# A change to a kernel

A Trainium2 kernel in Tile for eight cores. Each change is traced through the code before it is run; then its result is given, and at the end why.

## The inputs

From the reference program:

~~~python
D_MODEL = 1024
BATCH = 1
SEQ = 1024
DEPTH = 1
D_MIX = 2 * D_MODEL
SSD_WIDTH = D_MIX // 2
SSD_HEAD_DIM = 64
SSD_HEADS = SSD_WIDTH // SSD_HEAD_DIM
SSD_GROUPS = 2
SSD_HPG = SSD_HEADS // SSD_GROUPS
SSD_STATE = 128
CONV_WIDTH = 4
RET_WIDTH = D_MIX - SSD_WIDTH
RET_HEADS = 8
RET_V_DIM = RET_WIDTH // RET_HEADS
RET_QK_DIM = RET_V_DIM // 2
CHUNK = 128
D_FF = -(-8 * D_MODEL // (3 * 256)) * 256
ROPE_BASE = 10000.0
EPS = 1e-6
DT_MIN = 0.001
DT_MAX = 0.1
BC_WIDTH = SSD_GROUPS * SSD_STATE
CONV_CH = SSD_WIDTH + 2 * BC_WIDTH
QK_WIDTH = RET_HEADS * RET_QK_DIM
PROJ_SIZES = [SSD_WIDTH, CONV_CH, SSD_HEADS, QK_WIDTH, QK_WIDTH, RET_WIDTH, RET_WIDTH]
PROJ_SPLITS = [int(s) for s in np.cumsum(PROJ_SIZES)[:-1]]
D_PROJ = sum(PROJ_SIZES)
kernel_name = "hybrid_ssd_retention_parallel_heads"
_first_inputs = setup_float32
_narrow_inputs = setup_float32
~~~

The reference program's inputs, by name, type and shape, before any split over the cores:

~~~text
x: bfloat16 [1, 1024, 1024]
norm1_w: bfloat16 [1, 1024]
w_in: bfloat16 [1, 1024, 5648]
conv_w: bfloat16 [1, 4, 1536]
conv_b: bfloat16 [1, 1536]
dt_bias: bfloat16 [1, 16]
a_log: bfloat16 [1, 16]
d_skip: bfloat16 [1, 16]
ssd_norm_w: bfloat16 [1, 1024]
ret_norm_w: bfloat16 [1, 1024]
w_out: bfloat16 [1, 2048, 1024]
norm2_w: bfloat16 [1, 1024]
w_gate: bfloat16 [1, 1024, 2816]
w_up: bfloat16 [1, 1024, 2816]
w_down: bfloat16 [1, 2816, 1024]
final_norm_w: bfloat16 [1024]
~~~

## The kernel

This version passes the check below.

~~~python
import math
import numpy as np
import ml_dtypes
import concourse.bass as bass
import concourse.tile as tile
from concourse import mybir
from concourse.kernels.custom_comms.mesh import (
    tile_mesh_allgather_device,
    tile_mesh_alltoall_device,
)
from contextlib import ExitStack
BF = mybir.dt.bfloat16
F32 = mybir.dt.float32
ACT = mybir.ActivationFunctionType
ALU = mybir.AluOpType
GROUPS = [list(range(8))]
D = 1024
S = 1024
FF = 2816
EPS = 1e-6
NPRE = 5
def input_shard_spec():
    return {}
def _bf(a):
    return np.ascontiguousarray(np.asarray(a, dtype=np.float32).astype(ml_dtypes.bfloat16))
def _constants():
    f = np.float32
    c = {}
    c["ident"] = _bf(np.eye(128))
    perm = np.zeros((128, 128), f)
    for b in (0, 64):
        for m in range(32):
            perm[b + m + 32, b + m] = -1.0
            perm[b + m, b + m + 32] = 1.0
    c["perm"] = _bf(perm)
    half = 32
    inv = (10000.0 ** (-np.arange(half, dtype=np.float64) / half))
    ang = np.arange(S, dtype=np.float64)[None, :] * inv[:, None]
    cos = np.tile(np.cos(ang), (4, 1))
    sin = np.tile(np.sin(ang), (4, 1))
    cos[64:] *= 0.125
    sin[64:] *= 0.125
    c["cos"] = _bf(cos)
    c["sin"] = _bf(sin)
    lg = np.log1p(-np.exp2(-5.0 - np.arange(8, dtype=np.float64)))
    pos = np.arange(128, dtype=np.float64)
    diff = pos[None, :] - pos[:, None]
    mask = np.where(diff[None] >= 0, np.exp(np.maximum(diff, 0)[None] * lg[:, None, None]), 0.0)
    qd = np.exp((pos + 1)[None, :] * lg[:, None])
    qdb = np.broadcast_to(qd[:, None, :], (8, 128, 128))
    c["rethead"] = _bf(np.concatenate([mask, qdb], axis=2).reshape(1024, 256))
    kd = np.exp((127 - pos)[None, :] * lg[:, None])
    cd = np.broadcast_to(np.exp(128 * lg)[:, None], (8, 128))
    c["retsc"] = np.ascontiguousarray(np.stack([kd, cd], axis=2).astype(f).reshape(1024, 2))
    c["negmask"] = _bf(np.where(diff >= 0, 0.0, -30000.0))
    c["tri"] = np.where(diff >= 0, 1.0, 0.0).astype(f)
    sel = np.zeros((96, 32), f)
    for r in range(96):
        if r % 32 < 16:
            sel[r, r % 32] = 1.0
            sel[r, 16 + r % 32] = -1.0
    c["sel"] = _bf(sel)
    return c
def kernel(tc, ins, outs):
    nc = tc.nc
    pid = nc.partition_id()
    cst = {k: nc.inline_tensor(v, name="c_" + k) for k, v in _constants().items()}
    x_d = ins["x"][0]
    win = ins["w_in"][0].rearrange("(k p) n -> p k n", p=128)
    blk = pid // 2
    half = pid % 2
    grp = pid // 4
    es = ExitStack()
    with es:
        es.enter_context(nc.allow_non_contiguous_dma(reason="params"))
        wp = es.enter_context(tc.tile_pool(name="wp", bufs=1))
        fp = es.enter_context(tc.tile_pool(name="ffw", bufs=NPRE))
        ps = es.enter_context(tc.tile_pool(name="ps", bufs=6, space=bass.MemoryType.PSUM))
        pt = es.enter_context(tc.tile_pool(name="pt", bufs=2, space=bass.MemoryType.PSUM))
        sb = es.enter_context(tc.tile_pool(name="sb", bufs=1))
        rot = es.enter_context(tc.tile_pool(name="rot", bufs=2))
        es.enter_context(tc.manual_schedule())
        def T(shape, dt, name, tag=None):
            return sb.tile(shape, dt, name=name, tag=tag or name)
        def pst(name="p"):
            return ps.tile([128, 512], F32, name=name, tag="p")
        def ptt(name="t"):
            return pt.tile([128, 1024], BF, name=name, tag="t")
        def warm(n):
            p = pt.tile([128, 512], F32, name="warm", tag="t")
            for i in range(n):
                nc.tensor.matmul(p[:], ones[:], ones[:].unsqueeze(1).broadcast_to([128, 4, 128]), start=True, stop=True)
        def load_w(eng, w, off, n, o=0):
            eng.dma_start(w[:, :, o : o + n], win[:, :, bass.ds(off, n)])
        def table(eng, name, shape, dt, src):
            t = T(shape, dt, name)
            eng.dma_start(t[:], src)
            return t
        def col(name):
            return ins[name].rearrange("a c -> c a")
        def lane(name):
            return ins[name][0].rearrange("(k p) -> p k", p=128)
        xo = table(nc.sync, "xo", [128, D], BF, x_d[bass.ds(pid * 128, 128), :])
        ident = table(nc.sync, "ident", [128, 128], BF, cst["ident"][:, :])
        n1 = table(nc.sync, "n1", [128, 8], BF, lane("norm1_w"))
        wbc = T([128, 8, 128], BF, "wbc")
        wx = T([128, 8, 128], BF, "wx")
        wv = T([128, 8, 130], BF, "wv")
        wqk = T([128, 8, 128], BF, "wqk")
        wz = T([128, 8, 128], BF, "wz")
        wg_ = T([128, 8, 128], BF, "wgr")
        load_w(nc.sync, wbc, blk * 128 + 2048, 128)
        load_w(nc.scalar, wv, pid * 128 + 3600, 128)
        load_w(nc.scalar, wv, pid * 2 + 2560, 2, 128)
        cw = T([128, 2, 4], BF, "cw")
        cb = T([128, 2], BF, "cb")
        cwd = ins["conv_w"][0].rearrange("k c -> c k")
        for i, off in enumerate([pid * 128, blk * 128 + 1024]):
            nc.gpsimd.dma_start(cw[:, i, :], cwd[bass.ds(off, 128), :])
            nc.gpsimd.dma_start(cb[:, i : i + 1], col("conv_b")[bass.ds(off, 128), :])
        dtb = table(nc.gpsimd, "dtb", [128, 2], BF, ins["dt_bias"][0:1, bass.ds(pid * 2, 2)].broadcast_to([128, 2]))
        alog = table(nc.gpsimd, "alog", [128, 2], BF, ins["a_log"][0:1, bass.ds(pid * 2, 2)].broadcast_to([128, 2]))
        def gate(t):
            nc.vector.memset(t, 0.0)
        mhalf = T([128, 1], F32, "mhalf")
        nc.gpsimd.memset(mhalf[:], -0.5)
        nc.scalar.preload_act_table_set("silu_and_others")
        epst = T([128, 1], F32, "epst")
        nc.vector.memset(epst[:], EPS)
        ones = T([128, 128], BF, "ones")
        nc.vector.memset(ones[:], 1.0)
        onesf = T([128, 128], F32, "onesf")
        nc.vector.memset(onesf[:], 1.0)
        hTh = [T([128, 9, 4, 128], BF, f"hT{i}") for i in range(2)]
        for i in range(2):
            nc.vector.memset(hTh[i][:, 0, :, 125:128], 0.0)
        def rms_pow(ss):
            ms = rot.tile([128, 1], F32, name="ms")
            nc.vector.tensor_scalar(ms[:], ss[:, 0:1], ss[:, 1:2], EPS, op0=ALU.add, op1=ALU.add)
            r = rot.tile([128, 1], F32, name="r")
            nc.gpsimd.tensor_tensor(r[:], ms[:], mhalf[:], op=ALU.pow)
            return r
        def sq_act(src, ss):
            junk = rot.tile([128, 512], BF, name="junk")
            nc.scalar.activation(junk[:], src, ACT.Square, scale=1.0 / 32, accum_out=ss)
        def sq_dve(src, ss):
            junk = rot.tile([128, 512], BF, name="junk2", tag="ta")
            nc.vector.scalar_tensor_tensor(junk[:], src, 1.0 / D, src, op0=ALU.mult, op1=ALU.mult, accum_out=ss)
        warm(11)
        ss = rot.tile([128, 2], F32, name="ss")
        sq_act(xo[:, 0:512], ss[:, 0:1])
        sq_dve(xo[:, 512:1024], ss[:, 1:2])
        r = rms_pow(ss)
        xn = T([128, D], BF, "xn", "L")
        nc.vector.tensor_scalar(xn[:, 0:512], xo[:, 0:512], r[:], None, op0=ALU.mult)
        nc.scalar.mul(xn[:, 512:1024], xo[:, 512:1024], r[:])
        hown = [T([128, 4, 128], BF, f"hown{i}") for i in range(2)]
        cc1 = ExitStack()
        cc = cc1.enter_context(tc.collective(replica_groups=GROUPS, shared_outs=[hTh[0][:], hTh[1][:]], sems=4))
        waits = []
        for i in range(4):
            p = ptt()
            for k in range(2):
                ch = i * 2 + k
                nc.tensor.transpose(p[:, k * 128 : (k + 1) * 128], xn[:, ch * 128 : (ch + 1) * 128], ident[:])
            k0 = (i % 2) * 2
            own = hown[i // 2][:, k0 : k0 + 2, :]
            nc.vector.tensor_tensor(
                own,
                p[:, 0:256].rearrange("p (k t) -> p k t", k=2),
                n1[:, i * 2 : i * 2 + 2].unsqueeze(2).broadcast_to([128, 2, 128]),
                op=ALU.mult,
            )
            dst = hTh[i // 2][:, 1:9, k0 : k0 + 2, :]
            inc = cc.remote_dma_broadcast_einops(
                dst.rearrange("p r k t -> p r (k t)"),
                own.rearrange("p k t -> p (k t)"),
                remote_sem=cc.sems[i],
                repeat="R p f -> S p R f",
            )
            waits.append((cc.sems[i], inc, dst))
        for sem, inc, dst in waits:
            cc.wait_inc(sem, inc, acquire=[dst])
        cc1.close()
        warm(10)
        cwf = T([128, 2, 4], F32, "cwf")
        nc.vector.tensor_copy(cwf[:], cw[:])
        cbf = T([128, 2], F32, "cbf")
        nc.vector.tensor_copy(cbf[:], cb[:])
        dg = T([128, 2, 4, 128], BF, "dg")
        for i in (1, 0):
            for k in range(4):
                nc.vector.tensor_scalar(dg[:, i, k, :], ident[:], cwf[:, i, k : k + 1], None, op0=ALU.mult)
        vm = T([128, 8], F32, "vm")
        nc.vector.tensor_reduce(vm[:], wv[:, :, 0:128], axis=mybir.AxisListType.X, op=ALU.add)
        nc.vector.tensor_scalar(vm[:], vm[:], 1.0 / 128, None, op0=ALU.mult)
        for k in range(8):
            nc.vector.tensor_scalar(wv[:, k, 0:128], wv[:, k, 0:128], vm[:, k : k + 1], None, op0=ALU.subtract)
        gate(wqk[0:1, 0, 0:1])
        load_w(nc.sync, wqk, pid * 64 + 2576, 64)
        load_w(nc.sync, wqk, pid * 64 + 3088, 64, 64)
        dsk = T([128, 1], BF, "dsk")
        for h in range(2):
            nc.sync.dma_start(
                dsk[h * 64 : (h + 1) * 64, :], col("d_skip")[bass.ds(pid * 2 + h, 1), :].broadcast_to([64, 1])
            )
        perm = table(nc.sync, "perm", [128, 128], BF, cst["perm"][:, :])
        cosT = table(nc.sync, "cosT", [128, S], BF, cst["cos"][:, :])
        sinT = table(nc.sync, "sinT", [128, S], BF, cst["sin"][:, :])
        tri = table(nc.sync, "tri", [128, 128], F32, cst["tri"][:, :])
        sel = table(nc.sync, "sel", [96, 32], BF, cst["sel"][:, :])
        negm = table(nc.sync, "negm", [128, 128], BF, cst["negmask"][:, :])
        rh = table(nc.sync, "rh", [128, 256], BF, cst["rethead"][bass.ds(pid * 128, 128), :])
        rs = table(nc.sync, "rs", [128, 2], F32, cst["retsc"][bass.ds(pid * 128, 128), :])
        load_w(nc.sync, wx, pid * 128 + 1024, 128)
        def htok(k, lo, n):
            return hTh[k // 4][:, 1 + lo : 1 + lo + n, k % 4, :]
        def proj(w, hf):
            p = pst()
            for k in range(8):
                nc.tensor.matmul(p[:], w[:, k, :], htok(k, hf * 4, 4), start=(k == 0), stop=(k == 7))
            return p
        ubc = T([128, 3 + 512], BF, "ubc")
        v = T([128, 8, 128], BF, "v")
        dtr = T([128, 8, 2], F32, "dtr")
        pm = pst()
        ph = pst()
        pvs = [pst() for c in range(4)]
        for kk in (range(0, 2), range(2, 4), range(4, 6), range(6, 8)):
            for k in kk:
                nc.tensor.matmul(
                    pm[:], wbc[:, k, :], hTh[k // 4][:, bass.ds(half * 4 + 1, 4), k % 4, :], start=(k == 0), stop=(k == 7)
                )
            for k in kk:
                nc.tensor.matmul(
                    ph[:, 0:3], wbc[:, k, :], hTh[k // 4][:, bass.ds(half * 4, 1), k % 4, 125:128], start=(k == 0), stop=(k == 7)
                )
            for c in range(4):
                for k in kk:
                    nc.tensor.matmul(pvs[c][:, 0:130], htok(k, c, 1), wv[:, k, :], start=(k == 0), stop=(k == 7))
        nc.vector.tensor_copy(ubc[:, 3:], pm[:])
        nc.vector.tensor_copy(ubc[:, 0:3], ph[:, 0:3])
        for c in range(4):
            nc.scalar.copy(v[:, c, :], pvs[c][:, 0:128])
            nc.vector.tensor_copy(dtr[:, c, :], pvs[c][:, 128:130])
        def vproj(c):
            p = pst()
            for j in range(2):
                for k in range(8):
                    nc.tensor.matmul(
                        p[:, j * 130 : (j + 1) * 130], htok(k, c + j, 1), wv[:, k, :], start=(k == 0), stop=(k == 7)
                    )
            pv = p[:, 0:260].rearrange("p (j n) -> p j n", j=2)
            nc.scalar.copy(v[:, c : c + 2, :], pv[:, :, 0:128])
            nc.vector.tensor_copy(dtr[:, c : c + 2, :], pv[:, :, 128:130])
        bco = T([128, 512], BF, "bco")
        p = pst()
        for k in range(4):
            nc.tensor.matmul(p[:], dg[:, 1, k, :], ubc[:, k : k + 512], start=(k == 0), stop=(k == 3))
        nc.scalar.activation(bco[:], p[:], ACT.Silu, bias=cbf[:, 1:2])
        ebc = T([128, 8, 512], BF, "ebc")
        tile_mesh_allgather_device(tc, ebc[:], bco[:], "R p f -> S p R f", replica_groups=GROUPS)
        vproj(4)
        vproj(6)
        gate(wz[0:1, 0, 0:1])
        load_w(nc.sync, wz, pid * 128, 128)
        load_w(nc.sync, wg_, pid * 128 + 4624, 128)
        rnw = table(nc.sync, "rnw", [128, 1], BF, col("ret_norm_w")[bass.ds(pid * 128, 128), :])
        snw = table(nc.sync, "snw", [128, 8], BF, lane("ssd_norm_w"))
        n2 = table(nc.sync, "n2", [128, 8], BF, lane("norm2_w"))
        fnw = table(nc.sync, "fnw", [128, D], BF, ins["final_norm_w"][:].unsqueeze(0).broadcast_to([128, D]))
        wo = wp.tile([128, 16, D], BF, name="wo")
        wod = ins["w_out"][0].rearrange("(k p) n -> p k n", p=128)
        wgd = ins["w_gate"][0].rearrange("(k p) n -> p k n", p=128)
        wud = ins["w_up"][0].rearrange("(k p) n -> p k n", p=128)
        wdd = ins["w_down"][0].rearrange("(k p) n -> p k n", p=128)
        fw = {}
        def ffn_loads(g, tags=None):
            if tags:
                fgu = T([128, 2, 8, 256], BF, f"fgu{g}", tags[0])
                fg, fu = fgu[:, 0], fgu[:, 1]
                fd = T([128, 2, D], BF, f"fd{g}", tags[1])[:]
            else:
                fg = fp.tile([128, 8, 256], BF, name="fg")[:]
                fu = fp.tile([128, 8, 256], BF, name="fu")[:]
                fd = fp.tile([128, 2, D], BF, name="fd")[:]
            fw[g] = (fg, fu, fd)
            return [
                (fg, wgd[:, :, g * 256 : (g + 1) * 256]),
                (fu, wud[:, :, g * 256 : (g + 1) * 256]),
                (fd, wdd[:, 2 * g : 2 * g + 2, :]),
            ]
        pending = [(wo[:, k : k + 4, :], wod[:, k : k + 4, :]) for k in (0, 4, 8, 12)]
        for g in range(NPRE):
            pending += ffn_loads(g)
        def release(n):
            todo = pending[:n]
            del pending[:n]
            if todo:
                gate(todo[0][0][0:1, 0, 0:1])
            for dst, src in todo:
                nc.sync.dma_start(dst, src)
        nc.vector.tensor_tensor(dtr[:], dtr[:], dtb[:].unsqueeze(1).broadcast_to([128, 8, 2]), op=ALU.add)
        nc.scalar.preload_act_table_set("natural_log_exp_and_others")
        aneg = T([128, 2], F32, "aneg")
        nc.scalar.activation(aneg[:], alog[:], ACT.Exp)
        ab = T([128, 8, 2], F32, "ab")
        nc.scalar.activation(ab[:], dtr[:], ACT.Abs)
        nc.scalar.activation(ab[:], ab[:], ACT.Exp, scale=-1.0)
        nc.scalar.activation(ab[:], ab[:], ACT.Ln, bias=1.0)
        qk = T([128, S], BF, "qk")
        for hf in range(2):
            p = proj(wqk, hf)
            nc.scalar.copy(qk[:, hf * 512 : (hf + 1) * 512], p[:])
        ux = T([128, 3 + S], BF, "ux")
        cX = T([128, S], BF, "cX")
        nc.vector.memset(ux[:, 0:3], 0.0)
        dt = T([128, 8, 2], F32, "dt")
        nc.vector.scalar_tensor_tensor(dt[:], dtr[:], 0.0, ab[:], op0=ALU.max, op1=ALU.add)
        dta = T([128, 16], F32, "dta")
        nc.vector.scalar_tensor_tensor(
            dta[:].rearrange("p (c h) -> p c h", h=2),
            dt[:],
            -1.0,
            aneg[:].unsqueeze(1).broadcast_to([128, 8, 2]),
            op0=ALU.mult,
            op1=ALU.mult,
        )
        p = pst()
        nc.tensor.matmul(p[0:16, 128:256], dta[:], tri[:], start=True, stop=True)
        nc.tensor.matmul(p[:, 0:16], tri[:], dta[:], start=True, stop=True)
        nc.tensor.matmul(p[:, 16:32], onesf[:], dta[:], start=True, stop=True)
        acT = T([16, 128], F32, "acT")
        nc.vector.tensor_copy(acT[:], p[0:16, 128:256])
        tst = T([96, 128], BF, "tst")
        nc.vector.memset(tst[:], 0.0)
        for i in range(3):
            tb16 = T([16, 128], BF, f"tb16{i}")
            nc.vector.tensor_copy(tb16[:], acT[:])
            nc.vector.tensor_copy(tst[32 * i : 32 * i + 16, :], tb16[:])
            if i < 2:
                acT2 = T([16, 128], F32, f"acT{i}")
                nc.vector.tensor_tensor(acT2[:], acT[:], tb16[:], op=ALU.subtract)
                acT = acT2
        release(1)
        acs = T([128, 32], F32, "acs")
        nc.vector.tensor_copy(acs[:], p[:, 0:32])
        dece = T([128, 16], F32, "dece")
        nc.vector.tensor_tensor(dece[:], acs[:, 16:32], acs[:, 0:16], op=ALU.subtract)
        nc.scalar.activation(dece[:], dece[:], ACT.Exp)
        cdec = T([128, 16], F32, "cdec")
        nc.scalar.activation(cdec[:], acs[:, 16:32], ACT.Exp)
        qT = T([64, S], BF, "qT")
        kT = T([64, S], BF, "kT")
        qd = T([64, S], BF, "qd")
        for hf in range(2):
            p = proj(wx, hf)
            nc.scalar.copy(ux[:, 3 + hf * 512 : 3 + (hf + 1) * 512], p[:])
            sl = slice(hf * 512, (hf + 1) * 512)
            p = pst()
            nc.tensor.matmul(p[:], perm[:], qk[:, sl], start=True, stop=True)
            ta = rot.tile([128, 512], BF, name="ta")
            tb = rot.tile([128, 512], BF, name="tb")
            nc.vector.tensor_tensor(ta[:], p[:], sinT[:, sl], op=ALU.mult)
            nc.vector.tensor_tensor(tb[:], qk[:, sl], cosT[:, sl], op=ALU.mult)
            nc.vector.tensor_tensor(qT[:, sl], ta[0:64, :], tb[0:64, :], op=ALU.add)
            nc.vector.tensor_tensor(kT[:, sl], ta[64:128, :], tb[64:128, :], op=ALU.add)
            nc.vector.tensor_tensor(
                qd[:, sl].rearrange("p (c l) -> p c l", c=4),
                qT[:, sl].rearrange("p (c l) -> p c l", c=4),
                rh[0:64, 128:256].unsqueeze(1).broadcast_to([64, 4, 128]),
                op=ALU.mult,
            )
            release(1)
        cB = T([128, S], BF, "cB")
        cC = T([128, S], BF, "cC")
        nc.vector.tensor_copy(cB[:].rearrange("p (r f) -> p r f", r=2), ebc[:, bass.ds(grp * 2, 2), :])
        nc.vector.tensor_copy(cC[:].rearrange("p (r f) -> p r f", r=2), ebc[:, bass.ds(grp * 2 + 4, 2), :])
        L = T([128, 16, 128], BF, "L")
        E = T([128, 16, 128], BF, "E")
        def decay_e(g):
            p = pst()
            for j in range(4):
                ch = g * 4 + j
                nc.tensor.matmul(
                    p[:, j * 128 : (j + 1) * 128],
                    sel[:, ch : ch + 1].broadcast_to([96, 128]),
                    tst[:],
                    start=True,
                    stop=True,
                )
            nc.scalar.activation(E[:, g * 4 : g * 4 + 4, :], p[:].rearrange("p (c l) -> p c l", c=4), ACT.Exp)
        def decay_l(g):
            p = pst()
            nc.tensor.matmul(p[:], ident[:], negm[:].unsqueeze(1).broadcast_to([128, 4, 128]), start=True, stop=False)
            for j in range(4):
                ch = g * 4 + j
                nc.tensor.matmul(
                    p[:, j * 128 : (j + 1) * 128],
                    sel[:, ch : ch + 1].broadcast_to([96, 128]),
                    tst[:],
                    start=False,
                    stop=False,
                )
            nc.tensor.matmul(
                p[:],
                tst[:],
                sel[:, 16 + g * 4 : 20 + g * 4].unsqueeze(2).broadcast_to([96, 4, 128]),
                start=False,
                stop=True,
            )
            nc.scalar.activation(L[:, g * 4 : g * 4 + 4, :], p[:].rearrange("p (c l) -> p c l", c=4), ACT.Exp)
        for g in (0, 1):
            decay_e(g)
            decay_l(g)
        scT = T([128, 8, 128], BF, "scT")
        for hf in range(2):
            p = pst()
            for j in range(4):
                cs = slice((hf * 4 + j) * 128, (hf * 4 + j + 1) * 128)
                nc.tensor.matmul(p[:, j * 128 : (j + 1) * 128], kT[:, cs], qT[:, cs], start=True, stop=True)
            nc.vector.tensor_tensor(
                scT[:, hf * 4 : hf * 4 + 4, :],
                p[:].rearrange("p (c l) -> p c l", c=4),
                rh[:, 0:128].unsqueeze(1).broadcast_to([128, 4, 128]),
                op=ALU.mult,
            )
        release(2)
        snwf = T([128, 8], F32, "snwf")
        nc.vector.tensor_copy(snwf[:], snw[:])
        def wo_scale(k):
            nc.vector.tensor_scalar(wo[:, k, :], wo[:, k, :], snwf[:, k : k + 1], None, op0=ALU.mult)
        for k in range(4):
            wo_scale(k)
        kt = T([128, 8, 64], BF, "ktok")
        p = ptt()
        for c in range(8):
            nc.tensor.transpose(p[:, c * 64 : (c + 1) * 64], kT[:, c * 128 : (c + 1) * 128], ident[0:64, 0:64])
        nc.scalar.mul(kt[:].rearrange("p c d -> p (c d)"), p[:, 0:512], rs[:, 0:1])
        for g in (2, 3):
            decay_e(g)
            decay_l(g)
        Bt = T([128, 8, 128], BF, "Bt", "wv")
        p = ptt()
        for c in range(8):
            nc.tensor.transpose(p[:, c * 128 : (c + 1) * 128], cB[:, c * 128 : (c + 1) * 128], ident[:])
        nc.vector.tensor_copy(Bt[:].rearrange("p c n -> p (c n)"), p[:])
        for k in range(4, 8):
            wo_scale(k)
        cbs = []
        for hf in range(2):
            p = pst()
            for j in range(4):
                cs = slice((hf * 4 + j) * 128, (hf * 4 + j + 1) * 128)
                nc.tensor.matmul(p[:, j * 128 : (j + 1) * 128], cB[:, cs], cC[:, cs], start=True, stop=True)
            cb1 = rot.tile([128, 512], BF, name="cbs", tag="tb")
            nc.scalar.copy(cb1[:], p[:])
            cbs.append(cb1)
        release(2)
        nc.scalar.preload_act_table_set("silu_and_others")
        for hf in range(2):
            p = pst()
            for k in range(4):
                nc.tensor.matmul(
                    p[:], dg[:, 0, k, :], ux[:, hf * 512 + k : hf * 512 + k + 512], start=(k == 0), stop=(k == 3)
                )
            nc.scalar.activation(cX[:, hf * 512 : (hf + 1) * 512], p[:], ACT.Silu, bias=cbf[:, 0:1])
        rst = T([64, 8, 128], F32, "rst")
        rsb = T([64, 8, 128], BF, "rsb")
        for hf in range(2):
            p = pst()
            for j in range(4):
                c = hf * 4 + j
                if c < 7:
                    nc.tensor.matmul(p[0:64, j * 128 : (j + 1) * 128], kt[:, c, :], v[:, c, :], start=True, stop=True)
            for j in range(4):
                c = hf * 4 + j
                if c == 0:
                    nc.vector.tensor_copy(rst[:, 1, :], p[0:64, 0:128])
                elif c < 7:
                    nc.vector.scalar_tensor_tensor(
                        rst[:, c + 1, :], rst[:, c, :], rs[0:64, 1:2], p[0:64, j * 128 : (j + 1) * 128], op0=ALU.mult, op1=ALU.add
                    )
        nc.gpsimd.tensor_copy(rsb[:, 1:8, :], rst[:, 1:8, :])
        dskf = T([128, 1], F32, "dskf")
        nc.vector.tensor_copy(dskf[:], dsk[:])
        dgd = T([128, 128], BF, "dgd")
        nc.vector.tensor_scalar(dgd[:], ident[:], dskf[:], None, op0=ALU.mult)
        zs = T([128, S], BF, "zs")
        gs = T([128, S], BF, "gs")
        p = proj(wg_, 0)
        nc.scalar.activation(gs[:, 0:512], p[:], ACT.Silu)
        xd = T([128, 16, 64], BF, "xd", "wbc")
        xe = T([128, 16, 64], BF, "xe", "wx")
        p = ptt()
        for c in range(8):
            nc.tensor.transpose(p[:, c * 128 : (c + 1) * 128], cX[:, c * 128 : (c + 1) * 128], ident[:])
        nc.vector.tensor_tensor(
            xd[:],
            p[:].rearrange("p (c q) -> p c q", c=16),
            dt[:].rearrange("p c h -> p (c h)").unsqueeze(2).broadcast_to([128, 16, 64]),
            op=ALU.mult,
        )
        release(1)
        nc.gpsimd.tensor_tensor(xe[:], xd[:], dece[:].unsqueeze(2).broadcast_to([128, 16, 64]), op=ALU.mult)
        p = proj(wg_, 1)
        nc.scalar.activation(gs[:, 512:1024], p[:], ACT.Silu)
        Cs = E[:].rearrange("p (c h) l -> p c h l", h=2)
        sc = L[:].rearrange("p (c h) l -> p c h l", h=2)
        for hf in range(2):
            nc.vector.tensor_tensor(
                sc[:, hf * 4 : hf * 4 + 4],
                sc[:, hf * 4 : hf * 4 + 4],
                cbs[hf][:].rearrange("p (c l) -> p c l", c=4).unsqueeze(2).broadcast_to([128, 4, 2, 128]),
                op=ALU.mult,
            )
        release(2)
        nc.vector.tensor_tensor(
            Cs,
            Cs,
            cC[:].rearrange("p (c l) -> p c l", c=8).unsqueeze(2).broadcast_to([128, 8, 2, 128]),
            op=ALU.mult,
        )
        p = proj(wz, 0)
        nc.scalar.activation(zs[:, 0:512], p[:], ACT.Silu)
        rnwf = T([128, 1], F32, "rnwf")
        nc.vector.tensor_copy(rnwf[:], rnw[:])
        nc.vector.tensor_scalar(gs[:], gs[:], rnwf[:], None, op0=ALU.mult)
        sst = T([128, 8, 2, 64], F32, "sst")
        ssb = T([128, 8, 128], BF, "ssb", "wqk")
        for hf in range(2):
            p = pst()
            for j in range(4):
                c = hf * 4 + j
                if c < 7:
                    nc.tensor.matmul(
                        p[:, j * 128 : (j + 1) * 128],
                        Bt[:, c, :],
                        xe[:, 2 * c : 2 * c + 2, :].rearrange("p h q -> p (h q)"),
                        start=True,
                        stop=True,
                    )
            for j in range(4):
                c = hf * 4 + j
                if c == 0:
                    nc.vector.tensor_copy(sst[:, 1, :, :].rearrange("p h q -> p (h q)"), p[:, 0:128])
                elif c < 7:
                    for h in range(2):
                        nc.vector.scalar_tensor_tensor(
                            sst[:, c + 1, h, :],
                            sst[:, c, h, :],
                            cdec[:, 2 * c + h : 2 * c + h + 1],
                            p[:, j * 128 + h * 64 : j * 128 + h * 64 + 64],
                            op0=ALU.mult,
                            op1=ALU.add,
                        )
        nc.gpsimd.tensor_copy(ssb[:, 1:8, :], sst[:, 1:8].rearrange("p c h q -> p c (h q)"))
        release(2)
        p = proj(wz, 1)
        nc.scalar.activation(zs[:, 512:1024], p[:], ACT.Silu)
        nc.scalar.preload_act_table_set("natural_log_exp_and_others")
        rrecv = T([128, 8, 128], BF, "rrecv", "wgr")
        srecv = T([128, 8, 128], BF, "srecv", "ux")
        coll = ExitStack()
        cca = coll.enter_context(tc.collective(replica_groups=GROUPS, shared_outs=[rrecv[:], srecv[:]], sems=2))
        rbuf = T([128, S], BF, "rbuf", "cosT")
        py = []
        sqs = []
        for hf in range(2):
            p = pst()
            for j in range(4):
                c = hf * 4 + j
                o = p[:, j * 128 : (j + 1) * 128]
                nc.tensor.matmul(o, v[:, c, :], scT[:, c, :], start=True, stop=(c == 0))
                if c:
                    nc.tensor.matmul(o, rsb[:, c, :], qd[:, c * 128 : (c + 1) * 128], start=False, stop=True)
            sq = rot.tile([128, 512], BF, name="sq", tag="junk")
            nc.scalar.activation(sq[:], p[:], ACT.Square)
            py.append(p)
            sqs.append(sq)
        yns = []
        for hf in range(2):
            yn = rot.tile([128, 512], BF, name="yn", tag="ta")
            nc.vector.tensor_tensor(yn[:], py[hf][:], gs[:, hf * 512 : (hf + 1) * 512], op=ALU.mult)
            yns.append(yn)
        sbuf = T([128, S], BF, "sbufy", "wz")
        def ssd_out(hf):
            sl = slice(hf * 512, (hf + 1) * 512)
            p = pst()
            nc.tensor.matmul(p[:], dgd[:], cX[:, sl], start=True, stop=False)
            for j in range(4):
                c = hf * 4 + j
                for h in range(2):
                    o = p[64 * h : 64 * h + 64, j * 128 : (j + 1) * 128]
                    if c:
                        nc.tensor.matmul(o, ssb[:, c, h * 64 : h * 64 + 64], Cs[:, c, h, :], start=False, stop=False)
                    nc.tensor.matmul(o, xd[:, 2 * c + h, :], sc[:, c, h, :], start=False, stop=(j == 3))
            nc.vector.tensor_tensor(sbuf[:, sl], p[:], zs[:, sl], op=ALU.mult)
        p2s = []
        ssd_out(0)
        for hf in range(2):
            p2 = pst()
            nc.tensor.matmul(p2[:], ones[:], sqs[hf][:], start=True, stop=True)
            p2s.append(p2)
        ssd_out(1)
        warm(7)
        for hf in range(2):
            rstd = rot.tile([128, 512], F32, name="rstd")
            nc.scalar.activation(rstd[:], p2s[hf][:], ACT.Ln, bias=epst[:], scale=1.0 / 128)
            nc.scalar.activation(rstd[:], rstd[:], ACT.Exp, scale=-0.5)
            nc.vector.tensor_tensor(rbuf[:, hf * 512 : (hf + 1) * 512], yns[hf][:], rstd[:], op=ALU.mult)
        incs2 = cca.remote_dma_broadcast_einops(
            srecv[:], sbuf[:].rearrange("p (s f) -> p s f", s=8), remote_sem=cca.sems[1], rearrange="R P S F -> S P R F"
        )
        cca.wait_inc(cca.sems[1], incs2, acquire=[srecv[:]])
        incr = cca.remote_dma_broadcast_einops(
            rrecv[:], rbuf[:].rearrange("p (s f) -> p s f", s=8), remote_sem=cca.sems[0], rearrange="R P S F -> S P R F"
        )
        cca.wait_inc(cca.sems[0], incr, acquire=[rrecv[:]])
        coll.close()
        pending += ffn_loads(NPRE, ("ebc", "sst"))
        pending += ffn_loads(NPRE + 1, ("hT0", "E"))
        release(len(pending))
        sy2 = T([128, 8, 128], BF, "sy2", "sinT")
        nc.vector.tensor_tensor(sy2[:], srecv[:], srecv[:], op=ALU.mult)
        po = [[None, None], [None, None]]
        def sproj(g, o):
            p = pst()
            for k in range(4):
                nc.tensor.matmul(
                    p[:], srecv[:, g * 4 + k, :], wo[:, g * 4 + k, o * 512 : (o + 1) * 512], start=(k == 0), stop=(k == 3)
                )
            po[g][o] = p
        sproj(0, 0)
        pss = pt.tile([128, 512], F32, name="pss", tag="t")
        for k in range(8):
            g = k // 4
            nc.tensor.matmul(pss[:, g : g + 1], sy2[:, k, :], ones[:, 0:1], start=(k % 4 == 0), stop=(k % 4 == 3))
        sproj(1, 0)
        sproj(0, 1)
        sproj(1, 1)
        msg = T([128, 2], F32, "msg")
        nc.vector.tensor_scalar(msg[:], pss[:, 0:2], 1.0 / 512, EPS, op0=ALU.mult, op1=ALU.add)
        rg = T([128, 2], F32, "rg")
        nc.gpsimd.tensor_tensor(rg[:], msg[:], mhalf[:].broadcast_to([128, 2]), op=ALU.pow)
        x1 = T([128, D], F32, "x1", "rst")
        pr = []
        for o in range(2):
            sl = slice(o * 512, (o + 1) * 512)
            p = pst()
            for k in range(8):
                nc.tensor.matmul(p[:], rrecv[:, k, :], wo[:, 8 + k, sl], start=(k == 0), stop=(k == 7))
            pr.append(p)
        for o in range(2):
            sl = slice(o * 512, (o + 1) * 512)
            nc.vector.scalar_tensor_tensor(x1[:, sl], po[0][o][:], rg[:, 0:1], xo[:, sl], op0=ALU.mult, op1=ALU.add)
            nc.vector.scalar_tensor_tensor(x1[:, sl], po[1][o][:], rg[:, 1:2], x1[:, sl], op0=ALU.mult, op1=ALU.add)
        h2 = [T([128, 4, 128], BF, f"h2{i}", f"hown{i}") for i in range(2)]
        xb = T([128, D], BF, "xb", "L")
        ss = rot.tile([128, 2], F32, name="ss")
        warm(3)
        for i in range(2):
            sl = slice(i * 512, (i + 1) * 512)
            nc.vector.tensor_tensor(x1[:, sl], pr[i][:], x1[:, sl], op=ALU.add)
            nc.vector.tensor_copy(xb[:, sl], x1[:, sl])
            sq_act(x1[:, sl], ss[:, i : i + 1])
            p = ptt()
            for k in range(4):
                nc.tensor.transpose(p[:, k * 128 : (k + 1) * 128], xb[:, (i * 4 + k) * 128 : (i * 4 + k + 1) * 128], ident[:])
            nc.vector.tensor_tensor(
                h2[i][:],
                p[:, 0:512].rearrange("p (k t) -> p k t", k=4),
                n2[:, i * 4 : i * 4 + 4].unsqueeze(2).broadcast_to([128, 4, 128]),
                op=ALU.mult,
            )
        rn = rms_pow(ss)
        drn = T([128, 128], F32, "drn")
        nc.vector.tensor_scalar(drn[:], ident[:], rn[:], None, op0=ALU.mult)
        rbc = T([128, 128], F32, "rbc")
        da = pst()
        db = pst()
        def down(g, au):
            fd = fw[g][2]
            for acc, o in ((da, 0), (db, 512)):
                for j in range(2):
                    nc.tensor.matmul(
                        acc[:],
                        au[:, j * 128 : (j + 1) * 128],
                        fd[:, j, o : o + 512],
                        start=(g == 0 and j == 0),
                        stop=(g == 10 and j == 1),
                    )
        prev = None
        for g in range(11):
            if g >= NPRE + 2:
                for dst, src in ffn_loads(g):
                    nc.sync.dma_start(dst, src)
            fg, fu, fd = fw[g]
            p = pst()
            for w, o in ((fg, 0), (fu, 256)):
                for j in range(2):
                    for k in range(8):
                        nc.tensor.matmul(
                            p[:, o + j * 128 : o + (j + 1) * 128],
                            w[:, k, j * 128 : (j + 1) * 128],
                            h2[k // 4][:, k % 4, :],
                            start=(k == 0),
                            stop=(k == 7),
                        )
            if prev is not None:
                down(g - 1, prev)
            else:
                pr = pt.tile([128, 512], F32, name="prn", tag="t")
                nc.tensor.matmul(pr[:, 0:128], onesf[:], drn[:], start=True, stop=True)
                nc.scalar.copy(rbc[:], pr[:, 0:128])
            gu = rot.tile([128, 512], BF, name="gu", tag="tb")
            nc.vector.tensor_tensor(
                gu[:].rearrange("p (j t) -> p j t", j=4),
                p[:].rearrange("p (j t) -> p j t", j=4),
                rbc[:].unsqueeze(1).broadcast_to([128, 4, 128]),
                op=ALU.mult,
            )
            ga = rot.tile([128, 256], BF, name="ga")
            nc.scalar.activation(ga[:], gu[:, 0:256], ACT.Silu)
            au = rot.tile([128, 256], BF, name="au")
            nc.vector.tensor_tensor(au[:], ga[:], gu[:, 256:512], op=ALU.mult)
            prev = au
        down(10, prev)
        ss = rot.tile([128, 2], F32, name="ss")
        xf = T([128, D], F32, "xf", "hT1")
        for o, acc in ((0, da), (1, db)):
            sl = slice(o * 512, (o + 1) * 512)
            nc.vector.tensor_tensor(x1[:, sl], acc[:], x1[:, sl], op=ALU.add)
            sq_act(x1[:, sl], ss[:, o : o + 1])
        nc.vector.tensor_tensor(xf[:, 0:512], x1[:, 0:512], fnw[:, 0:512], op=ALU.mult)
        r = rms_pow(ss)
        nc.vector.tensor_tensor(xf[:, 512:1024], x1[:, 512:1024], fnw[:, 512:1024], op=ALU.mult)
        yo = T([128, D], BF, "yo", "cB")
        nc.vector.tensor_scalar(yo[:, 0:512], xf[:, 0:512], r[:], None, op0=ALU.mult)
        nc.scalar.mul(yo[:, 512:1024], xf[:, 512:1024], r[:])
        every = [T([128, 8, 512], BF, f"every{o}", ["ebc", "hT0"][o]) for o in range(2)]
        od = outs[0][0].rearrange("(r p) f -> p r f", p=128)
        with tc.collective(replica_groups=GROUPS, shared_outs=[every[0][:], every[1][:]], sems=2) as cc:
            incs = [
                cc.remote_dma_broadcast_einops(
                    every[o][:], yo[:, o * 512 : (o + 1) * 512], remote_sem=cc.sems[o], repeat="R p f -> S p R f"
                )
                for o in range(2)
            ]
            for o in range(2):
                cc.wait_inc(cc.sems[o], incs[o], acquire=[every[o][:]])
        for o in range(2):
            for q in range(2):
                nc.sync.dma_start(od[:, q * 4 : q * 4 + 4, o * 512 : (o + 1) * 512], every[o][:, q * 4 : q * 4 + 4, :])
~~~

## The check

Each version is built for the chip and then run in the instruction-level simulator with its race detector on. The run must end, and the outputs must be finite and agree with the reference within bounds. A version can fail by a data race, a semaphore race, a deadlock, NaN or inf, wrong values, a read of memory that it has not written, or a refusal by the build. The simulator fills memory that was never written with NaN and refuses most reads of bytes that still belong to an earlier tile. Tile gives a tile its slot at its first write; tiles of one tag take their slots in the order in which the code first writes them, while other ready work may be reordered; a deadlock over slots is found when the kernel is built.

## Change 1, to the kernel above

~~~diff
--- before.py
+++ after.py
@@ -100,18 +100,22 @@
             return ins[name].rearrange("a c -> c a")
         def lane(name):
             return ins[name][0].rearrange("(k p) -> p k", p=128)
-        xo = table(nc.sync, "xo", [128, D], BF, x_d[bass.ds(pid * 128, 128), :])
-        ident = table(nc.sync, "ident", [128, 128], BF, cst["ident"][:, :])
-        n1 = table(nc.sync, "n1", [128, 8], BF, lane("norm1_w"))
+        hTh = [T([128, 9, 2, 128], BF, f"hT{i}") for i in range(4)]
+        cc1 = ExitStack()
+        cc = cc1.enter_context(tc.collective(replica_groups=GROUPS, shared_outs=[t[:] for t in hTh], sems=4))
+        mhalf = T([128, 1], F32, "mhalf")
+        nc.gpsimd.memset(mhalf[:], -0.5)
         wbc = T([128, 8, 128], BF, "wbc")
         wx = T([128, 8, 128], BF, "wx")
         wv = T([128, 8, 130], BF, "wv")
         wqk = T([128, 8, 128], BF, "wqk")
         wz = T([128, 8, 128], BF, "wz")
         wg_ = T([128, 8, 128], BF, "wgr")
-        load_w(nc.sync, wbc, blk * 128 + 2048, 128)
+        xo = table(nc.sync, "xo", [128, D], BF, x_d[bass.ds(pid * 128, 128), :])
+        load_w(nc.scalar, wbc, blk * 128 + 2048, 128)
+        ident = table(nc.sync, "ident", [128, 128], BF, cst["ident"][:, :])
+        n1 = table(nc.sync, "n1", [128, 8], BF, lane("norm1_w"))
         load_w(nc.scalar, wv, pid * 128 + 3600, 128)
-        load_w(nc.scalar, wv, pid * 2 + 2560, 2, 128)
         cw = T([128, 2, 4], BF, "cw")
         cb = T([128, 2], BF, "cb")
         cwd = ins["conv_w"][0].rearrange("k c -> c k")
@@ -122,8 +126,6 @@
         alog = table(nc.gpsimd, "alog", [128, 2], BF, ins["a_log"][0:1, bass.ds(pid * 2, 2)].broadcast_to([128, 2]))
         def gate(t):
             nc.vector.memset(t, 0.0)
-        mhalf = T([128, 1], F32, "mhalf")
-        nc.gpsimd.memset(mhalf[:], -0.5)
         nc.scalar.preload_act_table_set("silu_and_others")
         epst = T([128, 1], F32, "epst")
         nc.vector.memset(epst[:], EPS)
@@ -131,8 +133,7 @@
         nc.vector.memset(ones[:], 1.0)
         onesf = T([128, 128], F32, "onesf")
         nc.vector.memset(onesf[:], 1.0)
-        hTh = [T([128, 9, 4, 128], BF, f"hT{i}") for i in range(2)]
-        for i in range(2):
+        for i in range(4):
             nc.vector.memset(hTh[i][:, 0, :, 125:128], 0.0)
         def rms_pow(ss):
             ms = rot.tile([128, 1], F32, name="ms")
@@ -155,14 +156,15 @@
         nc.vector.tensor_scalar(xn[:, 0:512], xo[:, 0:512], r[:], None, op0=ALU.mult)
         nc.scalar.mul(xn[:, 512:1024], xo[:, 512:1024], r[:])
         hown = [T([128, 4, 128], BF, f"hown{i}") for i in range(2)]
-        cc1 = ExitStack()
-        cc = cc1.enter_context(tc.collective(replica_groups=GROUPS, shared_outs=[hTh[0][:], hTh[1][:]], sems=4))
         waits = []
         for i in range(4):
             p = ptt()
             for k in range(2):
                 ch = i * 2 + k
                 nc.tensor.transpose(p[:, k * 128 : (k + 1) * 128], xn[:, ch * 128 : (ch + 1) * 128], ident[:])
+            if i == 1:
+                gate(wv[0:1, 0, 128:129])
+                load_w(nc.sync, wv, pid * 2 + 2560, 2, 128)
             k0 = (i % 2) * 2
             own = hown[i // 2][:, k0 : k0 + 2, :]
             nc.vector.tensor_tensor(
@@ -171,14 +173,14 @@
                 n1[:, i * 2 : i * 2 + 2].unsqueeze(2).broadcast_to([128, 2, 128]),
                 op=ALU.mult,
             )
-            dst = hTh[i // 2][:, 1:9, k0 : k0 + 2, :]
+            dst = hTh[i][:, 1:9]
             inc = cc.remote_dma_broadcast_einops(
                 dst.rearrange("p r k t -> p r (k t)"),
                 own.rearrange("p k t -> p (k t)"),
                 remote_sem=cc.sems[i],
                 repeat="R p f -> S p R f",
             )
-            waits.append((cc.sems[i], inc, dst))
+            waits.append((cc.sems[i], inc, hTh[i][:]))
         for sem, inc, dst in waits:
             cc.wait_inc(sem, inc, acquire=[dst])
         cc1.close()
@@ -209,12 +211,11 @@
         sinT = table(nc.sync, "sinT", [128, S], BF, cst["sin"][:, :])
         tri = table(nc.sync, "tri", [128, 128], F32, cst["tri"][:, :])
         sel = table(nc.sync, "sel", [96, 32], BF, cst["sel"][:, :])
-        negm = table(nc.sync, "negm", [128, 128], BF, cst["negmask"][:, :])
         rh = table(nc.sync, "rh", [128, 256], BF, cst["rethead"][bass.ds(pid * 128, 128), :])
         rs = table(nc.sync, "rs", [128, 2], F32, cst["retsc"][bass.ds(pid * 128, 128), :])
         load_w(nc.sync, wx, pid * 128 + 1024, 128)
         def htok(k, lo, n):
-            return hTh[k // 4][:, 1 + lo : 1 + lo + n, k % 4, :]
+            return hTh[k // 2][:, 1 + lo : 1 + lo + n, k % 2, :]
         def proj(w, hf):
             p = pst()
             for k in range(8):
@@ -229,11 +230,11 @@
         for kk in (range(0, 2), range(2, 4), range(4, 6), range(6, 8)):
             for k in kk:
                 nc.tensor.matmul(
-                    pm[:], wbc[:, k, :], hTh[k // 4][:, bass.ds(half * 4 + 1, 4), k % 4, :], start=(k == 0), stop=(k == 7)
+                    pm[:], wbc[:, k, :], hTh[k // 2][:, bass.ds(half * 4 + 1, 4), k % 2, :], start=(k == 0), stop=(k == 7)
                 )
             for k in kk:
                 nc.tensor.matmul(
-                    ph[:, 0:3], wbc[:, k, :], hTh[k // 4][:, bass.ds(half * 4, 1), k % 4, 125:128], start=(k == 0), stop=(k == 7)
+                    ph[:, 0:3], wbc[:, k, :], hTh[k // 2][:, bass.ds(half * 4, 1), k % 2, 125:128], start=(k == 0), stop=(k == 7)
                 )
             for c in range(4):
                 for k in kk:
@@ -277,9 +278,9 @@
         fw = {}
         def ffn_loads(g, tags=None):
             if tags:
-                fgu = T([128, 2, 8, 256], BF, f"fgu{g}", tags[0])
-                fg, fu = fgu[:, 0], fgu[:, 1]
-                fd = T([128, 2, D], BF, f"fd{g}", tags[1])[:]
+                fg = T([128, 8, 256], BF, f"fg{g}", tags[0])[:]
+                fu = T([128, 8, 256], BF, f"fu{g}", tags[1])[:]
+                fd = T([128, 2, D], BF, f"fd{g}", tags[2])[:]
             else:
                 fg = fp.tile([128, 8, 256], BF, name="fg")[:]
                 fu = fp.tile([128, 8, 256], BF, name="fu")[:]
@@ -392,7 +393,13 @@
             nc.scalar.activation(E[:, g * 4 : g * 4 + 4, :], p[:].rearrange("p (c l) -> p c l", c=4), ACT.Exp)
         def decay_l(g):
             p = pst()
-            nc.tensor.matmul(p[:], ident[:], negm[:].unsqueeze(1).broadcast_to([128, 4, 128]), start=True, stop=False)
+            nc.tensor.matmul(
+                p[:],
+                tst[:],
+                sel[:, 16 + g * 4 : 20 + g * 4].unsqueeze(2).broadcast_to([96, 4, 128]),
+                start=True,
+                stop=False,
+            )
             for j in range(4):
                 ch = g * 4 + j
                 nc.tensor.matmul(
@@ -400,16 +407,13 @@
                     sel[:, ch : ch + 1].broadcast_to([96, 128]),
                     tst[:],
                     start=False,
-                    stop=False,
+                    stop=(j == 3),
                 )
-            nc.tensor.matmul(
-                p[:],
-                tst[:],
-                sel[:, 16 + g * 4 : 20 + g * 4].unsqueeze(2).broadcast_to([96, 4, 128]),
-                start=False,
-                stop=True,
-            )
-            nc.scalar.activation(L[:, g * 4 : g * 4 + 4, :], p[:].rearrange("p (c l) -> p c l", c=4), ACT.Exp)
+            lg = L[:, g * 4 : g * 4 + 4, :]
+            nc.scalar.activation(lg, p[:].rearrange("p (c l) -> p c l", c=4), ACT.Exp)
+            nc.gpsimd.affine_select(
+                lg, lg, pattern=[[0, 4], [1, 128]], compare_op=ALU.is_ge, fill=0.0, base=0, channel_multiplier=-1
+            )
         for g in (0, 1):
             decay_e(g)
             decay_l(g)
@@ -618,8 +622,8 @@
         )
         cca.wait_inc(cca.sems[0], incr, acquire=[rrecv[:]])
         coll.close()
-        pending += ffn_loads(NPRE, ("ebc", "sst"))
-        pending += ffn_loads(NPRE + 1, ("hT0", "E"))
+        pending += ffn_loads(NPRE, ("hT0", "hT1", "sst"))
+        pending += ffn_loads(NPRE + 1, ("hT2", "hT3", "E"))
         release(len(pending))
         sy2 = T([128, 8, 128], BF, "sy2", "sinT")
         nc.vector.tensor_tensor(sy2[:], srecv[:], srecv[:], op=ALU.mult)
@@ -658,12 +662,15 @@
         h2 = [T([128, 4, 128], BF, f"h2{i}", f"hown{i}") for i in range(2)]
         xb = T([128, D], BF, "xb", "L")
         ss = rot.tile([128, 2], F32, name="ss")
-        warm(3)
         for i in range(2):
             sl = slice(i * 512, (i + 1) * 512)
-            nc.vector.tensor_tensor(x1[:, sl], pr[i][:], x1[:, sl], op=ALU.add)
-            nc.vector.tensor_copy(xb[:, sl], x1[:, sl])
-            sq_act(x1[:, sl], ss[:, i : i + 1])
+            nc.vector.tensor_tensor(xb[:, sl], pr[i][:], x1[:, sl], op=ALU.add)
+            if i == 0:
+                nc.vector.tensor_tensor(x1[:, sl], pr[i][:], x1[:, sl], op=ALU.add)
+                sq_act(x1[:, sl], ss[:, 0:1])
+        for i in range(2):
+            if i == 1:
+                warm(2)
             p = ptt()
             for k in range(4):
                 nc.tensor.transpose(p[:, k * 128 : (k + 1) * 128], xb[:, (i * 4 + k) * 128 : (i * 4 + k + 1) * 128], ident[:])
@@ -673,6 +680,8 @@
                 n2[:, i * 4 : i * 4 + 4].unsqueeze(2).broadcast_to([128, 4, 128]),
                 op=ALU.mult,
             )
+        nc.vector.tensor_tensor(x1[:, 512:1024], pr[1][:], x1[:, 512:1024], op=ALU.add)
+        sq_act(x1[:, 512:1024], ss[:, 1:2])
         rn = rms_pow(ss)
         drn = T([128, 128], F32, "drn")
         nc.vector.tensor_scalar(drn[:], ident[:], rn[:], None, op0=ALU.mult)
@@ -738,17 +747,15 @@
         yo = T([128, D], BF, "yo", "cB")
         nc.vector.tensor_scalar(yo[:, 0:512], xf[:, 0:512], r[:], None, op0=ALU.mult)
         nc.scalar.mul(yo[:, 512:1024], xf[:, 512:1024], r[:])
-        every = [T([128, 8, 512], BF, f"every{o}", ["ebc", "hT0"][o]) for o in range(2)]
+        cols = [(0, 512, "ebc"), (512, 768, "hT0"), (768, 1024, "hT2")]
+        every = [T([128, 8, b - a], BF, f"every{a}", tag) for a, b, tag in cols]
         od = outs[0][0].rearrange("(r p) f -> p r f", p=128)
-        with tc.collective(replica_groups=GROUPS, shared_outs=[every[0][:], every[1][:]], sems=2) as cc:
+        with tc.collective(replica_groups=GROUPS, shared_outs=[t[:] for t in every], sems=3) as cc:
             incs = [
-                cc.remote_dma_broadcast_einops(
-                    every[o][:], yo[:, o * 512 : (o + 1) * 512], remote_sem=cc.sems[o], repeat="R p f -> S p R f"
-                )
-                for o in range(2)
+                cc.remote_dma_broadcast_einops(t[:], yo[:, a:b], remote_sem=cc.sems[i], repeat="R p f -> S p R f")
+                for i, (t, (a, b, _)) in enumerate(zip(every, cols))
             ]
-            for o in range(2):
-                cc.wait_inc(cc.sems[o], incs[o], acquire=[every[o][:]])
-        for o in range(2):
-            for q in range(2):
-                nc.sync.dma_start(od[:, q * 4 : q * 4 + 4, o * 512 : (o + 1) * 512], every[o][:, q * 4 : q * 4 + 4, :])
+            for i, t in enumerate(every):
+                cc.wait_inc(cc.sems[i], incs[i], acquire=[t[:]])
+        for t, (a, b, _) in zip(every, cols):
+            nc.sync.dma_start(od[:, :, a:b], t[:])
~~~

### Trace

1. Hunks in order.
 - `hTh` becomes four `[128, 9, 2, 128]` tiles, tags hT0 to hT3. The first collective opens at the top, with `mhalf` right after it.
 - `wbc` moves to the scalar queue. The two dt columns of `wv` move to sync, behind a gate at i == 1.
 - The hTh memset now sits inside the collective. `dst` is `hTh[i][:, 1:9]` and the acquire covers the whole tile.
 - `negm` goes. `htok`, `pm` and `ph` index by k // 2 and k % 2.
 - `ffn_loads` takes three tags.
 - `decay_l` loses the mask matmul and gains a gpsimd `affine_select`.
 - The x1/xb block is reordered.
 - The output gather uses three tiles and three semaphores.

2. hTh indexing. Chunk ch = 2i + k is transposed in trip i and sent from `hown[i // 2][:, k0 : k0 + 2]` to `hTh[i]`. Trip 0 holds chunks 0 and 1, trip 1 holds 2 and 3, trip 3 holds 6 and 7. The reader takes k = 5 as `hTh[2][..., 1, :]`, which is chunk 5. k = 0 and k = 7 agree too. The weights are indexed by k unchanged. The three reading sites (`htok`, `pm`, `ph`) all changed, and no other line indexes hTh by k.

3. Is the memset inside the open collective a race with remote writes? The memset writes row 0, columns 125:128. Peers write rows 1 to 8. No byte is shared. The acquire `hTh[i][:]` covers row 0 and comes after the memset in code order, so `ph` reads at `half * 4` = 0 see zeros. Row 0 columns 0:125 are never written, but `ph` slices 125:128 only and htok starts at row 1, so the unwritten part has no reader. With half = 1, `ph` takes row 4, which is gathered data. How the collective treats a local write to a shared output while open lies in builder code that is not printed. On bytes, nothing conflicts.

4. Semaphores of the first collective. Four sems, one per trip. Each inc is waited on its own `cc.sems[i]`, as before, and `cc1.close()` follows all the waits. Opening early puts only loads, memsets, the norm and `warm(11)` between. None of these needs a peer, so no cycle forms.

5. The `wv` dt columns. `gate(wv[0:1, 0, 128:129])` writes one element, then `load_w(nc.sync, wv, ..., 2, 128)` writes columns 128:130 over it. That write-after-write is a Tile dependency from DVE to the DMA. The `vm` reduction and the subtract use columns 0:128. The first reader of 128:130 is the `pvs` matmul, much later in code. Every dt byte is therefore written before it is read. The gate may wait on the scalar load of `wv`, which depends on nothing.

6. `mhalf`, `xo`, `ident` and `n1` are still written before use. `wbc` on the ACT queue is a plain HWDGE load. The Trainium skill's DMA page says plain loads may be issued from SP or ACT.

7. `ffn_loads` tags. One hT tile is 9·2·128·2 = 4608 bytes. `fg` and `fu` are 8·256·2 = 4096. `sst` and `E` are 4096 and `fd` is 4096. `xf` is 1024·4 = 4096 in hT1. No slot grows, and four hT slots equal the old two. The last hTh readers are the `proj(wz, 1)` matmuls, before these loads. Tag orders: hT0 is hTh[0], fg5, every512; hT1 is hTh[1], fu5, xf; hT2 is hTh[2], fg6, every768; hT3 is hTh[3], fu6. Each successor is written after the predecessor's last reader in code: fu5 is last read at g = 5 and xf comes after `down(10)`. ebc goes directly to every0, 8192 bytes each; its last reader is the cB/cC copy. No tag order blocks itself.

8. `release(len(pending))`. Of 19 entries, releases 1, 1, 1, 2, 2, 1, 2, 2 take 12; 7 remain, plus 6. The first is still an fp tile, so its three-index gate slice is legal.

9. `decay_l` accumulation. The first matmul now covers all 512 columns with `start=True`: tst against sel columns 16 + ch gives -acs[s]. Four slices follow with `start=False` and add acs[l]. The bits were set over the bank by the first, so each slice adds. The exponent is acs[l] - acs[s] with s on partitions, as before without the mask.

10. The select. Value = 0·c + 1·l - p; `is_ge` keeps l >= s and fills 0 elsewhere. The old table was `diff = pos[None, :] - pos[:, None]`, keeping diff >= 0, the same triangle. L is in SBUF, so gpsimd may touch it. The write is in place with the same pattern, and each core works on its own partitions. The later DVE product `sc` reads L after the select through Tile's dependency.

11. Does the unmasked Exp overflow? For l < s the exponent is the sum of dt·|A| between l and s, which is positive. `DT_MAX` is 0.1 over up to 127 steps; a rate near 16 would give about 200, above fp32's limit near 88, so L would hold +inf there for a time. The rates depend on `a_log`, whose setup is not printed. The inf would be replaced by a select, not multiplied by a mask, so no inf·0 follows in the kernel's own lines. Whether an intermediate inf is refused is not shown. This remains the open risk. It does not arise if the rates are small.

12. The x1 block. `xb` for both halves is `pr[i] + x1`, written straight to bf16; one rounding equals the old copy. Half 0 then updates x1 and squares it. Half 1's xb reads the old x1, and its x1 add and square come after the h2 loop. Each half adds pr exactly once into x1. `ss[:, 1:2]` is written before `rms_pow(ss)`. `pr` is rebound only inside the g = 0 trip, after pr[1]'s last read is issued.

13. PSUM slots. po (4) and pr (2) fill six ps slots. The g = 0 `p` waits for one po bank, freed by earlier DVE work. pr[1] waits only on DVE, whose h2 product waits on transposes in the pt pool. In pt the order is p0, warm, p1 over two slots; p1 takes the slot that warm leaves after its matmuls or the one that p0 leaves after its h2 multiply. Neither needs p1. No cycle.

14. Output gather. Widths are 512, 256 and 256, with three sems, and `yo[:, a:b]` matches each tile. Each of three stores writes `od[:, :, a:b]`, shape [128, 8, b - a], equal to `t[:]`. Columns 0 to 1024 are covered once. The acquires precede the stores.

15. Weighing. Indexing, slots, semaphores and shapes close. The riskiest new access is the local memset of a shared output, closed by row 0 against `[:, 1:9]` and the whole-tile acquire. The remaining doubt is the unmasked Exp, which may make an inf on the way before the select clears it. The forecast is a pass, with NaN or inf the likeliest failure.

Verdict before the run: it passes the check (chance of passing: 66 in 100).

### Result

The version produced NaN or inf.

~~~text
concourse.bass_interp.WorkerFailure: Worker process crashed during simulation: 1 (exit code 1), 2 (exit code 1), 3 (exit code 1), 4 (exit code 1), 5 (exit code 1), 6 (exit code 1), 7 (exit code 1), 8 (exit code 1)
Worker 1 raised bass_rust.NonfiniteError: dt.float32@p_542_set:[[512, 128], [1, 512]]_acted has 20066 nonfinite elements, 30.6182861328125%
(The other workers' errors are in this exception's `raised`, and on stderr.)
~~~

## Trying a fix

Step 11 names this fault. The activated `p_542` spans 128 by 512 float32; its 20066 nonfinite elements, 30.6 percent, fit within the 32512 that `decay_l` discards below four diagonals. `Exp` itself must have a bounded input, because the select acts after it.

~~~diff
--- before.py
+++ after.py
@@ -410,4 +410,5 @@
                     stop=(j == 3),
                 )
+            nc.vector.tensor_scalar(p[:], p[:], 0.0, None, op0=ALU.min)
             lg = L[:, g * 4 : g * 4 + 4, :]
             nc.scalar.activation(lg, p[:].rearrange("p (c l) -> p c l", c=4), ACT.Exp)
~~~

Kept entries have l >= s, where the sum of negative `dta` terms is at most zero, so the cap leaves them alone up to rounding. Discarded entries become at most one and are then cleared. The added VectorE access uses the same float32 bank between the last matmul and `Exp`, without another slot. The remaining risk is a fault later in the run, such as a race or the select's behavior, that the crash hid. Chance of passing: 85 in 100.

The patched version passed the check.

The run confirms that with the argument of `Exp` capped at 0.0 the whole check passes, the select and the other hunks included; the patched version was not run on a chip. The patch cures the overflow and keeps `affine_select`. It gives up a direct step from the last matmul to `Exp`: each `decay_l` now has a VectorE pass over the bank between them. No other place needs mending: `decay_e`, `dece` and `cdec` take exponents that are not positive, up to rounding.

## Why change 1 failed

The rule comes from the message and the stated check: a non-finite result of an activation fails the run, even if a later instruction overwrites it. Before the change, `ident` times `negm` put -30000 on the l < s entries ahead of `Exp`, which then gave 0.

On a chip only the checker objects: by the code the select replaces the infs before any product reads `L` (not run).

The trace in hindsight. Step 11 found the overflow and then let it go: "The inf would be replaced by a select", and "Whether an intermediate inf is refused is not shown". The check's failure list names "NaN or inf" without limiting it to the outputs, so a later overwrite was no closure. Step 15 then forecast a pass with that risk open.

Step 11 also took `DT_MAX` = 0.1 as a bound on dt. The code computes dt from `dtr`, the projection plus `dtb`, through max, Abs, Exp and Ln, so nothing caps it at 0.1. Its own figure of about 200 already exceeded 88. The `a_log` values are not printed, but a mask of -30000 placed before Exp was the sign of what it protected.

Step 13 omits `da` and `db`, which are first written in `down(0)`, after the g = 1 `p`, and so take their slots then; earlier DVE work has freed the `po` slots, and no cycle follows. The run of the patched version showed no second fault.

To carry over. When a mask moves from before an Exp to a select after it, compute the largest argument at the entries that were masked; if it can pass about 88 in fp32, the activation itself yields inf and this check stops there.
